# A change to a kernel

A Trainium2 kernel in Tile. Each change is traced through the code before it is run; then its result is given, and at the end why.

## The inputs

From the reference program:

~~~python
D_MODEL = 1024
BATCH = 1
SEQ = 512
DEPTH = 2
GRID_W = 64
CTX_LEN = 256
HEAD_DIM = 64
H_ATT = 6
H_KV = 2
H_RET = 4
H_SSD = 6
SSD_GROUPS = 2
SSD_STATE = 128
SSD_CONV = 5
D_ATT = H_ATT * HEAD_DIM
D_KV = H_KV * HEAD_DIM
D_RET = H_RET * HEAD_DIM
D_SSD = H_SSD * HEAD_DIM
D_XBC = D_SSD + 2 * SSD_GROUPS * SSD_STATE
D_MIX = D_ATT + D_RET + D_SSD
D_FF = 4 * D_MODEL
IN_SPLITS = (D_ATT, D_KV, D_KV, D_RET, D_RET, D_RET, D_RET, D_SSD, D_XBC, 2 * H_SSD)
D_IN = sum(IN_SPLITS)
Q_BLOCK = 128
CHUNK = 128
ROPE_THETA = 10000.0
EPS = 1e-6
F32 = jnp.float32
kernel_name = 'hybrid_parallel_heads_dit_block'
_first_inputs = setup_inputs
_narrow_inputs = setup_inputs
~~~

The reference program's inputs, by name, type and shape:

~~~text
x: float32 [1, 512, 1024]
c: float32 [1, 1024]
ctx: float32 [1, 256, 1024]
c_ctx: float32 [1024]
w_mod: float32 [2, 1024, 6144]
b_mod: float32 [2, 6144]
norm_g: float32 [2, 4, 1024]
w_in: float32 [2, 1024, 2956]
w_out: float32 [2, 1024, 1024]
q_norm_g: float32 [2, 64]
k_norm_g: float32 [2, 64]
ret_decay_logit: float32 [2, 2, 4]
ret_gn_g: float32 [2, 256]
ret_gn_b: float32 [2, 256]
ssd_conv_w: float32 [2, 5, 896]
ssd_conv_b: float32 [2, 896]
ssd_dt_bias: float32 [2, 2, 6]
ssd_a_log: float32 [2, 2, 6]
ssd_d: float32 [2, 6]
ssd_norm_g: float32 [2, 384]
w_ff1: float32 [2, 1024, 4096]
w_ff2: float32 [2, 4096, 1024]
~~~

## The kernel

This version passes the check below. Parts that the changes do not touch are left out, as marked.

~~~python
from contextlib import ExitStack
import numpy as np
import concourse.bass as bass
import concourse.tile as tile
from concourse import mybir
from concourse._compat import with_exitstack
F32 = mybir.dt.float32
F32R = mybir.dt.float32r
F16 = mybir.dt.float16
I32 = mybir.dt.int32
BF16 = mybir.dt.bfloat16
AF = mybir.ActivationFunctionType
ALU = mybir.AluOpType
AX = mybir.AxisListType
PSUM = bass.MemoryType.PSUM
DRAM = bass.MemoryType.DRAM
D = 1024
SEQ = 512
CTX = 256
TOK = SEQ + CTX
DEPTH = 2
KC = D // 128
FF = 4 * D
GRID_W = 64
THETA = 10000.0
EPS = 1e-6
C_ID, C_TU, C_TL, C_COS, C_SIN, C_END = 0, 128, 256, 384, 640, 896
REL = 256
QA, KA, VA, QR, KR, VR, GR, Z0, XBC, DT0 = 0, 384, 512, 640, 896, 1152, 1408, 1664, 2048, 2944
R_B, R_G, R_CW, R_CB, R_SG, R_END = 0, 48, 80, 115, 122, 125
P_QG, P_KG, P_DTB, P_AL, P_RD, P_SD, P_END = 0, 64, 128, 140, 152, 160, 166
# ... lines 32 to 52 left out
def bc(ap, axis, n):
    a = ap.unsqueeze(axis)
    shape = list(a.shape)
    shape[axis] = n
    return a.broadcast_to(shape)
def run(gen, n=99):
    for _ in range(n):
        if next(gen, 0) == 0:
            break
# ... lines 62 to 91 left out
):
    nc = tc.nc
    V, S, G, T = nc.vector, nc.scalar, nc.gpsimd, nc.tensor
    def dump(name, ap):
        if dbg is not None and name in dbg:
            nc.sync.dma_start(dbg[name], ap)
    cp = ctx.enter_context(tc.tile_pool(name="cp", bufs=1))
    sm = ctx.enter_context(tc.tile_pool(name="sm", bufs=2))
    wp = ctx.enter_context(tc.tile_pool(name="wp", bufs=1))
    pp = ctx.enter_context(tc.tile_pool(name="pp", bufs=2, space=PSUM))
    dp = ctx.enter_context(tc.tile_pool(name="dp", bufs=1, space=DRAM))
    def pA(shape, name):
        return pp.tile(shape, F32, tag="pa", name=name)
    def pB(shape, name):
        return pp.tile(shape, F32, tag="pb", name=name)
    def pC(shape, name):
        return pp.tile(shape, F32, tag="pc", name=name)
    ident = cp.tile([128, 128], F32, name="ident")
    nc.sync.dma_start(ident, cst_d[:, C_ID : C_ID + 128])
    sel = cp.tile([128, 4], F32, name="sel")
# ... lines 112 to 115 left out
    for n in (2, 4):
        grp[n] = cp.tile([128, n], F32, name=f"grp{n}")
# ... lines 118 to 120 left out
    epsc = cp.tile([128, 1], F32, name="epsc")
    G.memset(epsc, EPS)
    onehot = cp.tile([128, 12], F32R, name="onehot")
    V.tensor_tensor(onehot, ident[:, 0:12], ident[:, 32:44], ALU.add)
    def transpose(o, i):
        T.transpose(o, i, ident[: i.shape[0], : i.shape[0]])
    def rsqrt(y, xin, n, use):
        h = sm.tile([128, n], F32, tag=f"rh_{use}", name="rq_h", bufs=2 if use in ("x", "qk") else 1)
        t = sm.tile([128, n], F32, tag=f"rt_{use}", name="rq_t", bufs=2 if use in ("x", "qk") else 1)
        i = t.bitcast(I32)
        V.tensor_single_scalar(i, xin.bitcast(I32), 1, ALU.arith_shift_right)
        V.tensor_scalar(y.bitcast(I32), i, -1.0, float(0x5F3759DF), ALU.mult, ALU.add)
        V.tensor_scalar(h, xin, -0.5, None, ALU.mult)
        for _ in range(3):
            if n == 1:
                V.scalar_tensor_tensor(t, y, h, y, ALU.mult, ALU.mult)
            else:
                V.tensor_tensor(t, y, y, ALU.mult)
                V.tensor_tensor(t, t, h, ALU.mult)
            V.scalar_tensor_tensor(y, t, 1.5, y, ALU.add, ALU.mult)
    def rsqrt_mean(y, ssum, use, D=D, n=1):
        h = sm.tile([128, n], F32, tag=f"mh_{use}", name="rm_h", bufs=3 if n == 1 else 1)
        t = sm.tile([128, n], F32, tag=f"mt_{use}", name="rm_t", bufs=3 if n == 1 else 1)
        S.activation(t, ssum, AF.Sqrt, scale=1.0 / D, bias=epsc)
        V.tensor_scalar(h, ssum, -0.5 / D, -0.5 * EPS, ALU.mult, ALU.add)
        V.reciprocal(y, t)
        if n == 1:
            V.scalar_tensor_tensor(t, y, h, y, ALU.mult, ALU.mult)
        else:
            V.tensor_tensor(t, y, y, ALU.mult)
            V.tensor_tensor(t, t, h, ALU.mult)
        V.scalar_tensor_tensor(y, t, 1.5, y, ALU.add, ALU.mult)
    def softplus(y, xin, n):
        e = sm.tile([128, n], F32, tag="sp_e", name="sp_e", bufs=1)
        s = sm.tile([128, n], F32, tag="sp_s", name="sp_s", bufs=1)
        q = sm.tile([128, n], F32, tag="sp_q", name="sp_q", bufs=1)
# ... lines 157 to 168 left out
    def wraw(src, shape, name):
        r = wp.tile([128, 1024], F32, tag="wr", name=f"wr_{name}", bufs=3)
        v = r[:, : shape[1] * shape[2]].rearrange("p (a b) -> p a b", a=shape[1])
        for s_ap, c0, n0 in src:
            nc.sync.dma_start(v[:, :, c0 : c0 + n0], s_ap)
        return v
    def wunit(src, shape, name, lo_eng=None, pool=None):
        h = (pool or wp).tile([128, 2144 if pool is None else 2048], F32R, tag="wh", name=f"wh_{name}", bufs=2 if name[:2] == "o1" and pool else 1 if pool else 3)
        l = (pool or wp).tile([128, 2144 if pool is None else 2048], F32R, tag="wl", name=f"wl_{name}", bufs=2 if name[:2] == "o1" and pool else 1 if pool else 3)
# ... lines 178 to 187 left out
    def wcols(w, k0, cols):
        return lambda a0, an: [(krows(w, k0 + a0, an, c, n), o, n) for c, o, n in cols]
    def krows(w, k0, kn, c0, cn):
        return w[k0 * 128 : (k0 + kn) * 128, c0 : c0 + cn].rearrange("(k p) n -> p k n", p=128)
    crow = sm.tile([R_END, 128], F32, tag="prow", name="crow", bufs=1)[0:16]
# ... lines 193 to 196 left out
    craw = sm.tile([128, 16], F32, tag="craw", name="craw")
    cth = sm.tile([128, 16], F32, tag="cth", name="cth")
    S.activation(craw, cps, AF.Copy, scale=0.5)
    S.activation(cth, craw, AF.Tanh)
    csil = cp.tile([128, KC, 2], F32, name="csil")
    V.scalar_tensor_tensor(csil.rearrange("p k v -> p v k"), cth.rearrange("p (v k) -> p v k", v=2), 1.0,
                           craw.rearrange("p (v k) -> p v k", v=2), ALU.add, ALU.mult)
    chl = cp.tile([128, KC, 4], F32R, name="chl")
    V.tensor_copy(chl[:, :, 0:4:2], csil)
    V.tensor_tensor(chl[:, :, 1:4:2], csil, chl[:, :, 0:4:2].bitcast(F32), ALU.subtract)
    grow = [dp.tile([2, 2, D], F32, name=f"grow{l}") for l in range(DEPTH)]
    pcol = [cp.tile([128, R_END], F32, name=f"pcol{l}") for l in range(DEPTH)]
    abc = [cp.tile([128, 4, KC, 2], F32, name=f"abc{l}") for l in range(DEPTH)]
    def load_pcol(l):
        r = sm.tile([R_END, 128], F32, tag="prow", name=f"prow{l}", bufs=1)
# ... lines 212 to 224 left out
    def mod_cols(l, sec, q, nrow):
# ... lines 226 to 233 left out
        t = sm.tile([128, 2, 4], F32, tag="mc_t", name=f"mc{l}_{sec}")
# ... lines 235 to 239 left out
        else:
            u = sm.tile([128, 4, 4], F32, tag="mc_u", name=f"mu{l}_{sec}")
# ... lines 242 to 251 left out
        else:
# ... lines 253 to 255 left out
            r = sm.tile([R_END, 128], F32, tag="prow", name=f"grow{l}_{sec}", bufs=1)[:8]
# ... lines 257 to 260 left out
    def mod_exact(l, sec, raw, row):
        q = pB([2, 512], f"mq{l}_{sec}")
        for k in range(KC):
            v = raw(f"m{l}_{sec}_{k}")
            nc.sync.dma_start(v, w_mod[l, k * 128 : (k + 1) * 128, sec * 512 : (sec + 1) * 512])
            T.matmul(q, csil[:, k, :], v, start=k == 0, stop=k == KC - 1)
            yield
        r = row([2, 512], f"mr{l}_{sec}")
        S.activation(r, q, AF.Copy)
        mod_cols(l, sec, r, 2)
    def mod_whole(l, sec, row):
        q = pB([2, 512], f"mq{l}_{sec}")
        for u in range(4):
            r = wraw(wcols(w_mod[l], 0, [(sec * 512, 0, 512)])(2 * u, 2), (128, 2, 512), f"m{l}_{sec}_{u}")
            for k in range(2):
                T.matmul(q, csil[:, 2 * u + k, :], r[:, k], start=u + k == 0, stop=u + k == 4)
            if u == 3:
                r = row([2, 512], f"mr{l}_{sec}")
                S.activation(r, q, AF.Copy)
            yield
        mod_cols(l, sec, r, 2)
# ... lines 282 to 318 left out
    def cond_cols(n):
        m = 128 // n
        K = D // m
        r = sm.tile([R_END, 128], F32, tag="prow", name="crow_g", bufs=1)
# ... lines 323 to 327 left out
        a = sm.tile([128, 2 * K], F32, tag=f"cg_a{n}", name="cg_a", bufs=1)
        t = sm.tile([128, 2 * K], F32, tag="cg_t", name="cg_t", bufs=1)
        S.activation(a, q, AF.Copy, scale=0.5)
# ... lines 331 to 333 left out
    def mod_groups(secs, acc, cs):
        n = len(secs)
        m = 128 // n
        for k in range(D // m):
            if k % 2 == 0:
                r2 = wp.tile([128, 1024], F32, tag="wr", name=f"wr_mg{secs[0][0]}_{secs[0][1]}_{k}", bufs=3).rearrange(
# ... lines 340 to 355 left out
        r = sm.tile([128, 2, 4, n], F32, tag="mg_r", name=f"mg{secs[0][0]}_{secs[0][1]}", bufs=1)
# ... lines 357 to 360 left out
    def gate_row(pool, l, which, stream):
        g = pool.tile([128, D], F32, tag="gate", name=f"gr{l}{which}{stream}")
        nc.sync.dma_start(g, grow[l][which, stream].partition_broadcast(128))
        return g
    def norm_stat(src, junk, root=True):
        ss = sm.tile([128, 1], F32, tag="nss", name="nss", bufs=3)
        rs = sm.tile([128, 1], F32, tag="nrs", name="nrs", bufs=3)
        S.activation(junk, src, AF.Square, accum_out=ss)
        if root:
            rsqrt_mean(rs, ss, "n")
            return rs
        V.tensor_scalar(ss, ss, 1.0 / D, EPS, ALU.mult, ALU.add)
        rsqrt(rs, ss, 1, "x")
        return rs
    def modulate(q, xv, tt, l, which, hT, lo_eng=None, ks=(0, KC), cut=KC // 2):
        st = 0 if tt < 4 else 1
        for k in range(*ks):
            A = abc[l][:, 2 * which, k, st : st + 1]
            B = abc[l][:, 2 * which + 1, k, st : st + 1]
# ... lines 380 to 387 left out
    def norm_tile(src, xh, tt, l, which, hT, lo_eng=None, half_bank=None):
        rs = norm_stat(src, xh)
        S.activation(xh, src, AF.Copy, scale=rs)
        if half_bank:
            q = [half_bank([128, 4, 128], f"nps{j}") for j in range(2)]
            q = [q[k // 4][:, k % 4, :] for k in range(KC)]
        else:
            q = pA([128, KC, 128], "nps")
            q = [q[:, k, :] for k in range(KC)]
        for k in range(KC):
            transpose(q[k], xh[:, k * 128 : (k + 1) * 128])
        modulate(q, xh.rearrange("p (k t) -> p k t", k=KC), tt, l, which, hT, lo_eng)
    def mm3(o, a, b, first, last):
        T.matmul(o, a[0], b[0], start=first, stop=False)
        T.matmul(o, a[0], b[1], start=False, stop=False)
        T.matmul(o, a[1], b[0], start=False, stop=last)
    xmid = [dp.tile([TOK, D], F32, name=f"xmid{l}") for l in range(DEPTH)]
    xend = dp.tile([TOK, D], F32, name="xend")
    def rows(ap, tt):
        return ap[tt * 128 : (tt + 1) * 128, :]
    def x_in(l, tt):
        if l == 0:
            return rows(x[0], tt) if tt < 4 else rows(xctx[0], tt - 4)
        return rows(xend, tt)
    def tiles(pool, name, n=6):
        return (pool.tile([128, n, KC, 128], F32R, tag="bigh", name=f"{name}_h"),
                pool.tile([128, n, KC, 128], F32R, tag="bigl", name=f"{name}_l"))
    def big(pool, name, ntok=TOK):
        return (pool.tile([128, KC, ntok], F32R, tag="bigh", name=f"{name}_h"),
                pool.tile([128, KC, ntok], F32R, tag="bigl", name=f"{name}_l"))
    def kv_unit(l):
        return wunit(wcols(w_in[l], 0, [(KA, 0, 256), (DT0, 256, 12)]), (128, 8, 268), f"kv{l}")
    def xbc_unit(l, js, eng=None):
        n = 128 * len(js)
        return wunit(wcols(w_in[l], 0, [(XBC + js[0] * 128, 0, n)]), (128, 8, n), f"xbc{l}{js[0]}", eng)
    def mixers(l, mp, hT, alloc_mix, kvw=None):
        wc = l < DEPTH - 1
        NQ = 6 if wc else 4
        NT = NQ * 128
        t3 = lambda shape, name, dt=F32: mp.tile(shape, dt, tag="t3", name=f"{name}{l}", bufs=4)
        u3 = lambda shape, name, dt=F32: mp.tile(shape, dt, tag="u3", name=f"{name}{l}", bufs=6)
        n9 = lambda shape, name, dt=F32: mp.tile(shape, dt, tag="n9", name=f"{name}{l}", bufs=2)
        m6 = lambda shape, name, dt=F32: mp.tile(shape, dt, tag="m6", name=f"{name}{l}", bufs=3)
        s1 = lambda shape, name, dt=F32: mp.tile(shape, dt, tag="s1", name=f"{name}{l}", bufs=3)
        par = pars[l]
        cst = mp.tile([128, C_END - C_TU], F32, tag="cst", name=f"cst{l}")
# ... lines 434 to 438 left out
        rel = mp.tile([128, REL], F32, tag="rel", name=f"rel{l}")
        nc.sync.dma_start(rel, rel_d)
        qad = dp.tile([TOK, 384], F32, name=f"qad{l}")
        kad = dp.tile([TOK, 128], F32, name=f"kad{l}")
        vad = dp.tile([TOK, 128], F32, name=f"vad{l}")
        qrd = dp.tile([TOK, 256], F32, name=f"qrd{l}")
        krd = dp.tile([TOK, 256], F32, name=f"krd{l}")
        vrd = dp.tile([TOK, 256], F32, name=f"vrd{l}")
        sgd = dp.tile([TOK, 256], F32, name=f"sgd{l}")
        szd = dp.tile([TOK, 384], F32, name=f"szd{l}")
        ssdd = dp.tile([TOK, 384], F32, name=f"ssdd{l}")
        attd = dp.tile([384, TOK], F32, name=f"attd{l}")
        tv = lambda d, n=6: d[0 : n * 128].rearrange("(t p) c -> p t c", p=128)
        v3 = lambda ap: ap.rearrange("p (h d) -> p h d", d=64)
        v4 = lambda ap: ap.rearrange("p (h x d) -> p h x d", x=2, d=32)
        hh, hl = hT
        def tm_group(name, n, cols, nt, consume, banks=(pB,), us=None):
            us = us or [wunit(wcols(w_in[l], 4 * u, cols), (128, 4, n), f"{name}{l}{u}", G if name == "qa" else None) for u in range(2)]
            for tt in range(nt):
                q = banks[tt % len(banks)]([128, 512], f"{name}p{l}{tt}")
                for k in range(KC):
                    u, i = divmod(k, KC // len(us))
                    mm3(q[:, :n], (hh[:, tt, k, :], hl[:, tt, k, :]), (us[u][0][:, i, :], us[u][1][:, i, :]), k == 0, k == KC - 1)
                consume(tt, q)
                yield
        def stage(n, name):
            return mp.tile([128, 512], F32, tag="st", name=f"st_{name}{l}", bufs=3)[:, :n]
        def rope(st, t, nh):
            t2 = s1([128, 384], "rp")[:, : nh * 64]
            sv = sinv[:, t].rearrange("p (x d) -> p x d", x=2)
            G.tensor_tensor(v4(t2)[:, :, :, 0:16], v4(st)[:, :, :, 16:32], bc(sv[:, :, 0:16], 1, nh), ALU.mult)
            G.tensor_tensor(v4(t2)[:, :, :, 16:32], v4(st)[:, :, :, 0:16], bc(sv[:, :, 16:32], 1, nh), ALU.mult)
            G.tensor_tensor(v3(st), v3(st), bc(cosv[:, t], 1, nh), ALU.mult)
            G.tensor_tensor(st, st, t2, ALU.add)
        def qk_norm(q, st, t, nh, goff, ms=None):
            n = nh * 64
            late = ms is not None
            if not late:
                ms = sm.tile([128, 8], F32, tag="qk_m", name="qk_m")[:, :nh]
                rs = sm.tile([128, 8], F32, tag="qk_r", name="qk_r")[:, :nh]
# ... lines 479 to 489 left out
        dtr = cp.tile([128, 6, 12], F32, tag="dtr", name=f"dtr{l}")
        kvr = {}
        kvt = m6([128, 6, 256], "kvt")
        def c_kv(t, q):
            if t % 3 == 0 and l == 0:
                kvr[t // 3] = kvt[:, t : t + 3, :]
            elif t % 3 == 0:
                kvr[t // 3] = wp.tile([128, D], F32, tag="wr", name=f"kvr{l}{t}", bufs=3)[:, 0:768].rearrange(
                    "p (t c) -> p t c", t=3)
            S.activation(kvr[t // 3][:, t % 3, :], q[:, 0:256], AF.Copy)
            V.tensor_tensor(dtr[:, t, :], q[:, 256:268], par[:, P_DTB : P_DTB + 12], ALU.add)
# ... lines 501 to 505 left out
        def kv_post():
            for i in range(2):
# ... lines 508 to 511 left out
                ms = sm.tile([128, 3, 2], F32, tag="km", name=f"km{l}{i}")
                rs = sm.tile([128, 3, 2], F32, tag="kr", name=f"kr{l}{i}")
# ... lines 514 to 524 left out
        def mod_secs(*secs):
            if l == 0:
                for s in secs:
                    yield from (mod_whole if s in (6,7,8,9,) else mod_split)(0, s, lambda shape, name: mp.tile([128, 512], F32, tag="fcol", name=name)[: shape[0]])
        def chain(*gens):
            for g in gens:
                yield from g
        mods_gen = mod_secs(*range(4, 10))
        dtv = mp.tile([128, 6, 12], F32, tag="dtv", name=f"dtv{l}")
        la = mp.tile([128, 6, 12], F32, tag="la", name=f"la{l}")
        fcol = mp.tile([128, 512], F32, tag="fcol", name=f"fcol{l}")[:, :384].rearrange("p (t c) -> p t c", t=6)
        wst = mp.tile([128, 6, 12], F32, tag="wst", name=f"wst{l}")
        dec = mp.tile([128, 6, 12], F32, tag="dec", name=f"dec{l}")
        expf = mp.tile([128, 6, 12], F32, tag="expf", name=f"expf{l}")
        ncol = mp.tile([128, 6, 12], F32, tag="ncol", name=f"ncol{l}")
        frow = u3([128, TOK], "frow", F32R)
        def decays():
            softplus(dtv.rearrange("p a b -> p (a b)"), dtr.rearrange("p a b -> p (a b)"), 72)
            ea = sm.tile([128, 12], F32, tag="ea", name=f"ea{l}")
# ... lines 544 to 567 left out
        BT, CT = {}, {}
# ... lines 569 to 608 left out
        for js in ((3, 4), (5, 6), (0, 1), (2,)):
            h, lo = kvw[1] if js[0] == 3 and len(kvw) > 1 else xbc_unit(l, js)
            for i, j in enumerate(js):
# ... lines 612 to 615 left out
                if j == 5:
                    decays()
        y_tok = n9([128, 6, 384], "y_tok")
        gfb = {}
        def ssd_mask(g):
            q = pA([128, 6, 128], f"G{l}{g}")
            for t in range(NQ):
                T.matmul(q[:, t, :], BT[g][:, tcol(t) : tcol(t) + 128], CT[g][:, tcol(t) : tcol(t) + 128], start=True, stop=True)
            gfb[g] = m6([128, 2, 6, 128], f"gfb{g}")
            V.tensor_tensor(gfb[g][:, 0, :NQ], q[:, :NQ], bc(triu, 1, NQ), ALU.mult)
            V.tensor_tensor(gfb[g][:, 1, :NQ], q[:, :NQ], gfb[g][:, 0, :NQ], ALU.subtract)
        mats = {}
        def ssd_head_a(h):
            g = h // 3
            gf = gfb[g]
            a = t3([128, 6, 128], f"a{h}")
            for d in range(2):
                r = 6 * d + h
                qf = pA([128, 6, 128], f"F{l}{h}{d}")
                qv = qf.rearrange("p a b -> p (a b)")
                oh = onehot[:, r : r + 1].broadcast_to([128, 128])
                T.matmul(qv[:, 0:512], oh, frow[:, 0:512], start=True, stop=True)
                if wc:
                    T.matmul(qv[:, 512:768], oh, frow[:, 512:768], start=True, stop=True)
                for t in range(NQ):
                    if d == 0:
                        S.activation(a[:, t, :], qf[:, t, :], AF.Identity, bias=ncol[:, t, r : r + 1])
                    else:
                        V.scalar_tensor_tensor(a[:, t, :], qf[:, t, :], ncol[:, t, r : r + 1], a[:, t, :], ALU.add, ALU.min)
            S.activation(a[:, :NQ], a[:, :NQ], AF.Exp)
            tb = t3([128, 6, 128], f"tb{h}")
            G.tensor_tensor(tb[:, :NQ], gf[:, 1, :NQ], bc(dtv[:, :NQ, 6 + h], 2, 128), ALU.mult)
            for t in range(NQ):
                V.scalar_tensor_tensor(tb[:, t, :], gf[:, 0, t, :], dtv[:, t, h : h + 1], tb[:, t, :], ALU.mult, ALU.add)
            G.tensor_tensor(tb[:, :NQ], tb[:, :NQ], a[:, :NQ], ALU.mult)
            mats[h] = tb
        def ssd_head_b(h):
            o = 64 * (h % 2)
            xc = slice((h // 2) * 128, (h // 2 + 1) * 128)
            for t0, t1 in ((0, 4), (4, 6))[: 2 if wc else 1]:
                q = pC([128, t1 - t0, 128], f"yi{l}{h}{t0}")
                for t in range(t0, t1):
                    T.matmul(q[:, t - t0, :], mats[h][:, t, :], xs_tok[:, t, xc], start=True, stop=True)
                yv = y_tok[:, t0:t1, h * 64 : (h + 1) * 64]
                V.tensor_tensor(yv, yv, q[:, :, o : o + 64], ALU.add)
        sst = [mp.tile([128, 6, 64], F32, tag=f"S{d}", name=f"S{l}{d}") for d in range(2)]
        orders = ([4, 5, 0, 1, 2, 3], [5, 4, 3, 2, 1, 0])
        def ssd_state(i):
            for d in range(2):
# ... lines 665 to 668 left out
                if i < 5:
                    vw = s1([128, 6, 64], "vw")
                    V.tensor_tensor(vw, v3(xs_tok[:, t]), bc(wst[:, t, hs], 2, 64), ALU.mult)
                if i > 0 and (wc or t < 4):
                    q = pC([128, 6, 64], f"in{l}{d}{i}")
                    for g in range(2):
                        T.matmul(f2(q[:, 3 * g : 3 * g + 3, :]), CT[g][:, tcol(t) : tcol(t) + 128],
                                 f2(st[:, 3 * g : 3 * g + 3, :]), start=True, stop=True)
                    yv = v3(y_tok[:, t])
                    for h in range(6):
                        V.scalar_tensor_tensor(yv[:, h, :], q[:, h, :], expf[:, t, 6 * d + h : 6 * d + h + 1], yv[:, h, :],
                                               ALU.mult, ALU.add)
                if i < 5:
                    q = pC([128, 6, 64], f"ds{l}{d}{i}")
                    for g in range(2):
                        T.matmul(f2(q[:, 3 * g : 3 * g + 3, :]), b_tok[:, t, g * 128 : (g + 1) * 128],
# ... lines 685 to 691 left out
        qss = mp.tile([128, 6, 6], F32, tag="qss", name=f"qss{l}")
        qrs = mp.tile([128, 6, 6], F32, tag="qrs", name=f"qrs{l}")
        G.memset(qss, 1.0)
        def c_qa(t, q):
            st = stage(384, f"qa{t}")
            qk_norm(q[:, 0:384], st, t, 6, P_QG, qss[:, t, :])
            nc.sync.dma_start(tv(qad)[:, t, :], st)
        def c_krv(t, q):
            st = stage(512, f"krv{t}")
            S.activation(st, q, AF.Copy)
            if t < 4:
                rope(st[:, 0:256], t, 4)
            nc.sync.dma_start(tv(krd)[:, t, :], st[:, 0:256])
            nc.sync.dma_start(tv(vrd)[:, t, :], st[:, 256:512])
        def c_qg(t, q):
            st = stage(512, f"qg{t}")
            th = s1([128, 384], f"th{t}")[:, 0:256]
            S.activation(st[:, 0:256], q[:, 0:256], AF.Copy)
            S.activation(th, q[:, 256:512], AF.Tanh, scale=0.5)
            S.activation(st[:, 256:512], q[:, 256:512], AF.Copy, scale=0.5)
            V.scalar_tensor_tensor(st[:, 256:512], th, 1.0, st[:, 256:512], ALU.add, ALU.mult)
            nc.sync.dma_start(tv(sgd)[:, t, :], st[:, 256:512])
            if t < 4:
                rope(st[:, 0:256], t, 4)
            nc.sync.dma_start(tv(qrd)[:, t, :], st[:, 0:256])
        def c_z(t, q):
            st = stage(384, f"zt{t}")
            hz = s1([128, 384], f"zh{t}")
            S.activation(st, q[:, 0:384], AF.Tanh, scale=0.5)
            S.activation(hz, q[:, 0:384], AF.Copy, scale=0.5)
            V.scalar_tensor_tensor(st, st, 1.0, hz, ALU.add, ALU.mult)
            nc.sync.dma_start(tv(szd)[:, t, :], st)
        fill = chain(tm_group("qa", 384, [(QA, 0, 384)], NQ, c_qa), tm_group("z", 384, [(Z0, 0, 384)], NQ, c_z))
        ssd_mask(0)
        ssd_head_a(0)
        ssd_mask(1)
        nf = [1, 1, 1, 1, 1, 1, 1, 1, 1, 1, 1, 1] if wc else [1, 1, 1, 1, 1, 1, 1, 1, 1, 1, 1, 1]
        for h in range(6):
            run(fill, nf[2 * h])
            if h < 5:
                ssd_head_a(h + 1)
            run(fill, nf[2 * h + 1])
            ssd_state(h)
            if h == 0:
                for t in range(NQ):
                    (G, V)[t % 2].tensor_tensor(v3(y_tok[:, t]), v3(xs_tok[:, t]), bc(par[:, P_SD : P_SD + 6], 2, 64), ALU.mult)
            ssd_head_b(h)
        run(fill)
        ssq = sm.tile([128, 6], F32, tag="ssq", name=f"ssq{l}")
        rq = sm.tile([128, 6], F32, tag="rqs", name=f"rqs{l}")
        G.memset(ssq, 1.0)
        for t in range(NQ):
            sz = s1([128, 384], f"sz{t}")
            nc.sync.dma_start(sz, tv(szd)[:, t, :])
            yv = y_tok[:, t, :]
            G.tensor_tensor(yv, yv, sz, ALU.mult)
            S.activation(sz, yv, AF.Square, accum_out=ssq[:, t : t + 1])
        V.tensor_scalar(ssq, ssq, 1.0 / 384, EPS, ALU.mult, ALU.add)
        rsqrt(rq, ssq, 6, "ssd")
        for t in range(NQ):
            S.activation(y_tok[:, t, :], y_tok[:, t, :], AF.Copy, scale=rq[:, t : t + 1])
        nc.sync.dma_start(tv(ssdd, NQ), y_tok[:, :NQ, :])
        def dup_T(d, h, nt, nm):
            dd = t3([128, 6, 2, 64], f"dd{nm}")
            for j in range(2):
                nc.sync.dma_start(dd[:, :nt, j, :], tv(d, nt)[:, :, h * 64 : (h + 1) * 64])
            q = pA([128, TOK], f"dT{nm}{l}")
            for t in range(nt):
                transpose(q[:, t * 128 : (t + 1) * 128], dd[:, t].rearrange("p a b -> p (a b)"))
            return q[:, : nt * 128]
        def stack_k(d, h, nm):
            q = dup_T(d, h, 6, f"k{nm}")
            k1 = u3([128, TOK], f"k1{nm}", F32R)
            S.activation(k1, q, AF.Copy, scale=0.125)
            V.scalar_tensor_tensor(k1[64:128], q[64:128], 0.125, k1[64:128].bitcast(F32), ALU.mult, ALU.subtract)
            return k1
        def split_q(d, h, nm):
            q = dup_T(d, h, NQ, f"q{nm}")
            qh = u3([128, TOK], f"qh{nm}", F32R)
            ql = u3([128, TOK], f"ql{nm}", F32R)
            S.activation(qh[:, :NT], q, AF.Copy)
            V.tensor_tensor(ql[:, :NT], q, qh[:, :NT].bitcast(F32), ALU.subtract)
            return qh, ql
        vraw = t3([128, 6, 128], "vraw")
        nc.sync.dma_start(vraw, tv(vad))
        vat = n9([128, 6, 2, 128], "vat", F32R)
        vr4 = vraw.rearrange("p t (h d) -> p t h d", d=64)
# ... lines 779 to 781 left out
        qsv = qss.rearrange("p a b -> p (a b)")
        V.tensor_scalar(qsv, qsv, 1.0 / 64, EPS, ALU.mult, ALU.add)
        rsqrt(qrs.rearrange("p a b -> p (a b)"), qsv, 36, "qa")
        def att_prep(h):
            if h % 3 == 0:
                ak[h // 3] = stack_k(kad, h // 3, f"a{h // 3}")
            aq[h] = split_q(qad, h, f"a{h}")
        def att_head(h):
            hk = h // 3
            k1 = ak[hk]
            qh, ql = aq[h]
            den = sm.tile([128, 6], F32, tag="den", name=f"den{l}{h}")
            mx = sm.tile([128, 6], F32, tag="mx", name=f"mx{l}{h}")
            odd = h % 2
            main, other = (slice(64, 128), slice(0, 64)) if odd else (slice(0, 64), slice(64, 128))
            for tp in range(NQ // 2):
                k0, nk = (0, 6) if tp < 2 else (4, 2)
                PT = [m6([128, 2, 3, 256], f"PT{h}{tp}{i}", F32R) for i in range(2 if nk == 6 else 1)]
                for t in (2 * tp, 2 * tp + 1):
                    qc = slice(t * 128, (t + 1) * 128)
                    q = pA([128, nk * 128], f"s{l}{h}{t}")
                    for b0 in range(0, nk * 128, 512):
                        b1 = min(b0 + 512, nk * 128)
                        kk = k1[:, k0 * 128 + b0 : k0 * 128 + b1]
                        T.matmul(q[:, b0:b1], qh[:, qc], kk, start=True, stop=False)
                        T.matmul(q[:, b0:b1], ql[:, qc], kk, start=False, stop=True)
                    V.tensor_reduce(mx[:, t : t + 1], q, AX.X, ALU.max, negate=True)
                    p = t3([128, nk, 128], f"P{h}{t}")
                    pf = p.rearrange("p a b -> p (a b)")
                    V.tensor_tensor(mx[:, t : t + 1], mx[:, t : t + 1], qrs[:, t, h : h + 1], ALU.mult)
                    S.activation(pf, q, AF.Exp, bias=mx[:, t : t + 1], scale=qrs[:, t, h : h + 1], accum_out=den[:, t : t + 1])
                    V.reciprocal(den[:, t : t + 1], den[:, t : t + 1])
                    if t % 2:
                        S.activation(pf, pf, AF.Copy, scale=den[:, t : t + 1])
                    else:
                        V.tensor_scalar(pf, pf, den[:, t : t + 1], None, ALU.mult)
                    dc = slice((t % 2) * 128, (t % 2 + 1) * 128)
                    for i in range(len(PT)):
                        n = min(nk, 3)
                        q2 = pC([128, n, 128], f"pt{l}{h}{t}{i}")
                        for kt in range(n):
                            transpose(q2[:, kt, :], p[:, 3 * i + kt, :])
                        S.activation(PT[i][:, 0, :n, dc], q2, AF.Copy)
                        V.tensor_tensor(PT[i][:, 1, :n, dc], q2, PT[i][:, 0, :n, dc].bitcast(F32), ALU.subtract)
                o = pC([128, 256], f"pv{l}{h}{tp}")
                for kt in range(nk):
                    for j in range(2):
                        T.matmul(o, vat[:, k0 + kt, hk, :], PT[kt // 3][:, j, kt % 3, :], start=kt == 0 and j == 0,
                                 stop=kt == nk - 1 and j == 1)
                f = s1([128, 256], f"fo{h}{tp}")[main]
                S.activation(f, o[other], AF.Copy)
                V.tensor_tensor(f, f, o[main], ALU.add)
                nc.sync.dma_start(attd[h * 64 : (h + 1) * 64, tp * 256 : (tp + 1) * 256], f)
                yield
        lg = sm.tile([128, 8], F32, tag="lg", name=f"lg{l}")
        ng = sm.tile([128, 8], F32, tag="ng", name=f"ng{l}")
        nlg = sm.tile([128, 8], F32, tag="nlg", name=f"nlg{l}")
        lgc = sm.tile([128, 4], F32, tag="lgc", name=f"lgc{l}", bufs=1)
        g128 = sm.tile([128, 4], F32, tag="g128", name=f"g128{l}", bufs=1)
        kwt = sm.tile([128, 4, 2], F32, tag="kwt", name=f"kwt{l}", bufs=1)
# ... lines 842 to 845 left out
        V.tensor_copy(lgc[64:128], lg[64:128, 4:8])
        S.activation(g128, lgc, AF.Exp, scale=128.0)
        V.tensor_scalar(kwt[:, :, 0], lg[:, 0:4], rel[:, 127:128], None, ALU.mult)
        V.tensor_scalar(kwt[:, :, 1], nlg[:, 4:8], rel[:, 0:1], None, ALU.mult)
# ... lines 850 to 852 left out
        def ret_decay(h):
            W = n9([128, 2304], f"W{h}")
            V.tensor_scalar(W[:, 256:384], rel[:, 0:128], nlg[:, 4 + h : 5 + h], None, ALU.mult)
            V.scalar_tensor_tensor(W[:, 0:128], rel[:, 0:128], lg[:, h : h + 1], W[:, 256:384], ALU.mult, ALU.min)
            S.activation(W[:, 0:128], W[:, 0:128], AF.Exp)
            S.activation(W[:, 128:256], rel[:, 128:256], AF.Exp, scale=lgc[:, h : h + 1])
            rw[h] = W
        def ret_prep(h):
            W = rw[h]
            dup = [t3([128, 6, 2, 64], f"dd{i}r{h}") for i in "kq"]
            for dd, d, nt in ((dup[0], krd, 6), (dup[1], qrd, NQ)):
                for j in range(2):
                    nc.sync.dma_start(dd[:, :nt, j, :], tv(d, nt)[:, :, h * 64 : (h + 1) * 64])
            kw = W[:, 1152:1920].rearrange("p (t x d) -> p t x d", t=6, x=2)
            G.tensor_tensor(kw, dup[0], bc(bc(kwt[:, h], 1, 6), 3, 64), ALU.mult)
# ... lines 868 to 874 left out
            q2 = u3([128, TOK], f"q2{h}")
            S.activation(kT[:, :NT], ps[0][0:64, :NT], AF.Copy, scale=0.125)
            S.activation(qT[:, :NT], ps[1][0:64, :NT], AF.Copy)
            t128 = lambda ap: ap[:, :NT].rearrange("p (t c) -> p t c", c=128)
# ... lines 879 to 881 left out
        def ret_head(h):
            kT, kw = rk[h]
            qT, q2 = rqq[h]
            W = rw[h]
# ... lines 886 to 889 left out
            R = W[:, 384:1152].rearrange("p (t c) -> p t c", t=6)
            for t0, t1 in ((0, 4), (4, 6))[: 2 if wc else 1]:
                q = pC([128, t1 - t0, 128], f"rs{l}{h}{t0}")
                for t in range(t0, t1):
                    ts = slice(t * 128, (t + 1) * 128)
                    T.matmul(q[:, t - t0], kT[:, ts], qT[:, ts], start=True, stop=True)
                V.tensor_tensor(R[:, t0:t1], q, bc(W[:, 0:128], 1, t1 - t0), ALU.mult)
            ds = pC([128, 6, 64], f"rd{l}{h}")
            for t in range(6):
                T.matmul(ds[:, t], kw[:, t].rearrange("p a b -> p (a b)"), v[:, t], start=True, stop=True)
            yield
            st = mp.tile([128, 6, 64], F32, tag=f"S{h % 2}", name=f"rst{l}{h}")
# ... lines 902 to 911 left out
            yield
            y = pB([128, 6, 64], f"ry{l}{h}")
            for t in range(NQ):
                T.matmul(y[:, t], R[:, t], v[:, t], start=True, stop=False)
# ... lines 916 to 919 left out
            var = sm.tile([128, 6], F32, tag="var", name=f"var{l}{h}")[:, :NQ]
            rs = sm.tile([128, 6], F32, tag="grs", name=f"grs{l}{h}")[:, :NQ]
            S.activation(sq, y[:, :NQ], AF.Square)
            V.tensor_reduce(var, sq, AX.X, ALU.add)
            if True and h == 3:
                rsqrt_mean(rs, var, "gn", 64, NQ)
            else:
                V.tensor_scalar(var, var, 1.0 / 64, EPS, ALU.mult, ALU.add)
                rsqrt(rs, var, NQ, "gn")
            d = ry[pr][:, :NQ, h % 2, :]
            V.tensor_tensor(d, y[:, :NQ], bc(rs, 2, 64), ALU.mult)
# ... lines 931 to 934 left out
        def ret_gain(h):
            hs = slice(h * 64, (h + 1) * 64)
            gb = s1([128, 2, 64], f"gb{h}")
            for i, ap in enumerate((ret_gn_g[l], ret_gn_b[l])):
                nc.sync.dma_start(gb[:, i], ap[hs].partition_broadcast(128))
            a, b = (ryt[h % 2][:, c : c + 384].rearrange("p (t d) -> p t d", d=64)[:, :NQ] for c in (768, 1152))
            nc.sync.dma_start(a, tv(sgd, NQ)[:, :, hs])
            G.tensor_tensor(b, a, bc(gb[:, 1], 1, NQ), ALU.mult)
            G.tensor_tensor(a, a, bc(gb[:, 0], 1, NQ), ALU.mult)
            gs[h] = (a, b)
        def centre_v(h):
            v = vrr[:, :, h * 64 : (h + 1) * 64]
            mu = sm.tile([128, 6], F32, tag="mu", name=f"mu{l}{h}")
            V.tensor_reduce(mu, v, AX.X, ALU.add)
            V.tensor_scalar(mu, mu, 1.0 / 64, None, ALU.mult)
            V.tensor_tensor(v, v, bc(mu, 2, 64), ALU.subtract)
        def put(kc, q, scale=None, lo_eng=None):
            hi = mh[:, kc, :NT]
            S.activation(hi, q, AF.Copy, scale=1.0 if scale is None else scale)
            if scale is None:
                (lo_eng or V).tensor_tensor(ml[:, kc, :NT], q, hi.bitcast(F32), ALU.subtract)
            else:
                V.scalar_tensor_tensor(ml[:, kc, :NT], q, scale, hi.bitcast(F32), ALU.mult, ALU.subtract)
        def put_tok(kc, f):
            q = pA([128, TOK], f"sT{l}{kc}")
            for t in range(NQ):
                transpose(q[:, t * 128 : (t + 1) * 128], f[:, t, :])
            put(kc, q[:, :NT], None if kc < 5 else pcol[l][:, R_SG + kc - 5 : R_SG + kc - 4])
        def put_ssd(j):
            f = t3([128, 6, 128], f"fr{j}")
            nc.sync.dma_start(f[:, :NQ], tv(ssdd, NQ)[:, :, j * 128 : (j + 1) * 128])
            put_tok(5 + j, f)
        def put_att(j):
            f = t3([128, TOK], f"fa{j}")
            nc.sync.dma_start(f[:, :NT], attd[j * 128 : (j + 1) * 128, :NT])
            put(j, f[:, :NT], None, G)
        fill = chain(tm_group("krv", 512, [(KR, 0, 512)], 6, c_krv, (pB, pC)),
                     tm_group("qg", 512, [(QR, 0, 256), (GR, 256, 256)], NQ, c_qg), mods_gen)
        att_prep(0)
        for h in range(6):
            if h < 5:
                att_prep(h + 1)
            else:
                ret_decay(0)
            for _ in att_head(h):
                run(fill, 1)
        mixT = alloc_mix()
        mh, ml = mixT
        vrr = m6([128, 6, 256], "vrr")
        nc.sync.dma_start(vrr, tv(vrd))
        ret_prep(0)
        centre_v(0)
# ... lines 987 to 990 left out
        for h in range(4):
            if h == (3, 2)[l] and l in (0,1,):
                wpre = wout_units(l, (0,))
            if h == (3, 3)[l] and wpre:
                wo = wout_begin(l, mixT, wpre, 6)
            if h < 3:
                ret_decay(h + 1)
                ret_prep(h + 1)
                centre_v(h + 1)
            for i, _ in enumerate(ret_head(h)):
                run(fill, 5)
                if i == 1:
                    ret_gain(h)
                if i in (0,2) and puts:
                    puts.pop(0)()
                run(wo, 2)
        run(fill)
        run(wo)
        return mixT, wpre
    WO_ORDER = [5, 6, 7, 0, 1, 2, 3, 4]
    def wout_unit(l, half, u, pool=None):
        return wunit(wcols(w_out[l], 4 * u, [(half * 512, 0, 512)]), (128, 4, 512), f"o{l}{half}{u}", None, pool)
    def wout_units(l, halves):
        us = {(half, u): wout_unit(l, half, u) for half in halves for u in ((1, 0) if half == 0 else (1,))}
        return us, [None, None], [0, 0]
    def wout_part(mixT, us, q, half, k, cols, first, last):
        mh, ml = mixT
        h, lo = us[half, k // 4]
        mm3(q, (mh[:, k, cols], ml[:, k, cols]), (h[:, k % 4, :], lo[:, k % 4, :]), first, last)
    def wout_begin(l, mixT, pre, n):
        us, q, done = pre
        for i in range(n):
            half, j = divmod(i, 6)
            if i == 0:
                t = pA([128, 2, 512], f"op{l}0")
                q[:] = [t[:, 0], t[:, 1]]
            wout_part(mixT, us, q[half], half, WO_ORDER[j], slice(0, 128), j == 0, False)
            done[half] = j + 1
            yield
    def wout_phase(l, cpool, mixT, h2T):
        NQ = 6 if l < DEPTH - 1 else 4
        mixT, wpre = mixT
        us, q0, done = wpre or ({}, [None, None], [0, 0])
        for half in range(2):
            for u in (1, 0):
                if (half, u) not in us:
                    us[half, u] = wout_unit(l, half, u, cpool if half == 1 and (u == 0 or l == 1) else None)
        for tt in range(NQ):
            cols = slice(tt * 128, (tt + 1) * 128)
# ... lines 1040 to 1043 left out
            for half in range(2):
                d = done[half] if tt == 0 else 0
                q.append(q0[half] if tt == 0 and q0[0] is not None else (pB, pC)[tt % 2]([128, 512], f"op{l}{half}{tt}"))
                for i in range(d, KC):
                    wout_part(mixT, us, q[half], half, WO_ORDER[i], cols, i == 0, i == KC - 1)
            last = tt == NQ - 1
            if last:
                pre = ff_begin(l, h2T)
            sandwich(cpool, q, g1, x_in(l, tt), rows(xmid[l], tt), tt, l, 1, h2T, V, 2, pC if last else None)
        for i in range(2, len(pre[1])):
            ff1_part(pre[1][i], h2T, pre[0][i // 2], i % 2, 0, 256)
        return pre
    def sandwich(pool, o, gate, xsrc, xdst, tt, nl, nwhich, hT, eng, bufs=2, half_bank=None, geng=None):
        xt = pool.tile([128, D], F32, tag="xt", name="xt", bufs=bufs)
        t = pool.tile([128, D], F32, tag="tt", name="tt", bufs=bufs)
        nc.sync.dma_start(xt, xsrc)
        geng = geng or V
        junk = pool.tile([128, 512], F32, tag="junk", name="junk", bufs=2)
        ss = sm.tile([128, 2], F32, tag="oss", name="oss", bufs=3)
        rs = sm.tile([128, 1], F32, tag="ors", name="ors", bufs=3)
        hv = (slice(0, 512), slice(512, 1024))
        for j in range(2):
            S.activation(junk, o[j], AF.Square, accum_out=ss[:, j : j + 1])
        for j in range(2):
            geng.tensor_tensor(t[:, hv[j]], o[j], gate[:, hv[j]], ALU.mult)
        V.tensor_tensor(ss[:, 0:1], ss[:, 0:1], ss[:, 1:2], ALU.add)
        rsqrt_mean(rs, ss[:, 0:1], "o")
        for cs in hv if hT is None and tt == SEQ // 128 - 1 else (slice(0, D),):
            V.scalar_tensor_tensor(xt[:, cs], t[:, cs], rs, xt[:, cs], ALU.mult, ALU.add)
            nc.sync.dma_start(xdst[:, cs], xt[:, cs])
        if hT is not None:
            norm_tile(xt, t, tt, nl, nwhich, hT, eng, half_bank)
    def load_w1(l, b, v, eng=None):
        return wunit(wcols(w_ff1[l], 0, [(b * 512 + v * 256, 0, 256)]), (128, 8, 256), f"f{l}{b}{v}", eng)
    def ff1_part(q, h2T, w, fc, t0, t1):
        hh, hl = h2T
        wh, wl = w
        fs = slice(fc * 128, (fc + 1) * 128)
        ts = slice(t0 // 128, t1 // 128)
        qv = q[:, t0:t1].rearrange("p (t c) -> p t c", c=128)
        for k in range(KC):
            mm3(qv, (wh[:, k, fs], wl[:, k, fs]), (hh[:, ts, k, :], hl[:, ts, k, :]), k == 0, k == KC - 1)
# ... lines 1086 to 1098 left out
    def ff_phase(l, fp, h2T, pre, alloc_next):
        wc = l < DEPTH - 1
        NQ = 6 if wc else 4
        NT = NQ * 128
        kvw = []
        acc = [fp.tile([128, D], F32, tag="acc", name=f"acc{l}{t}", bufs=NQ) for t in range(NQ)]
        NB = FF // 512
        w1, qpre = pre
        secs = [[(0, 10), (0, 11)]] + [[(1, s + i) for i in range(4)] for s in range(0, 12, 4)] if wc else []
        ga = lambda m, s: fp.tile([128, 2, 512], F32, tag="ga", name=f"ga{m}_{s}", bufs=2)
        cs = {n: cond_cols(n) for n in (2, 4)} if wc else None
        mods_gen = (y for s in secs for y in mod_groups(s, ga(*s[0]), cs[len(s)]))
        for b in range(NB):
# ... lines 1112 to 1114 left out
            for v in range(2):
                w = (w1[v] if v < len(w1) else load_w1(l, 0, 1)) if b == 0 else w1 if v == 0 else load_w1(l, b, 1)
                for fc in range(2):
# ... lines 1118 to 1125 left out
                    uh = fp.tile([128, NT], F32R, tag="uh", name=f"uh{l}", bufs=4)
                    ul = fp.tile([128, NT], F32R, tag="ul", name=f"ul{l}", bufs=4)
                    r = fp.tile([128, D], F32, tag="xt", name=f"r{l}", bufs=3)[:, :NT]
# ... lines 1129 to 1138 left out
            def ff2(tt, fpart):
                cols = slice(tt * 128, (tt + 1) * 128)
                if tt not in qs:
                    qs[tt] = [P([128, 512], f"f2{l}{b}{tt}{half}") for half, P in enumerate((pB, pC))]
                for half in range(2):
                    ns = slice(half * 512, (half + 1) * 512)
                    for f in fpart:
                        mm3(qs[tt][half], (uu[f][0][:, cols], uu[f][1][:, cols]),
                            (w2[f // 2][0][:, f % 2, ns], w2[f // 2][1][:, f % 2, ns]), f == 0, f == 3)
# ... lines 1148 to 1176 left out
    def load_par(l):
        pars[l] = cp.tile([128, P_END], F32, tag="par", name=f"par{l}")
        for o, n, ap in (
            (P_QG, 64, q_norm_g[l]),
            (P_KG, 64, k_norm_g[l]),
            (P_DTB, 12, dt_bias[l].rearrange("a b -> (a b)")),
            (P_AL, 12, a_log[l].rearrange("a b -> (a b)")),
            (P_RD, 8, ret_decay[l].rearrange("a b -> (a b)")),
            (P_SD, 6, ssd_d[l]),
        ):
            nc.sync.dma_start(pars[l][:, o : o + n], ap.partition_broadcast(128))
    def start(mp, hT):
        raws = [lambda name, tag=tag, n=n: mp.tile([128, 776], F32, tag=tag, name=name, bufs=n)[:, :512]
                for tag, n in (("u3", 6), ("t3", 4))]
        acc = mp.tile([128, 1536], F32, tag="m6", name="acc_m", bufs=3)[:, :1024].rearrange("p (s n) -> p s n", s=2)
        def weave(a, b):
            for _ in a:
                next(b, None)
                yield
            yield from b
        row = lambda shape, name: mp.tile([128, 512], F32, tag="fcol", name=name)[: shape[0]]
        def gens():
            yield from mod_exact(0, 0, raws[0], row)
            yield from weave(mod_exact(0, 2, raws[0], row), mod_sums(0, 1, acc, raws[1]))
            yield from mod_exact(0, 3, raws[1], row)
        gemv = gens()
        kvw = []
        big9 = [mp.tile([128, 2304], F32, tag="n9", name=f"x9{i}", bufs=2) for i in range(2)]
        big6 = [mp.tile([128, 1536], F32, tag="m6", name=f"x6{i}", bufs=3) for i in range(2)]
        xT = [b[:, o : o + D] for b, o in ((big9[0], 0), (big9[0], D), (big9[1], 0), (big9[1], D), (big6[0], 0), (big6[1], 0))]
        ss = sm.tile([128, 6], F32, tag="xss", name="xss", bufs=1)
        rs = sm.tile([128, 6], F32, tag="xrs", name="xrs", bufs=1)
# ... lines 1209 to 1238 left out
    L = ExitStack()
    pa = L.enter_context(tc.tile_pool(name="pa", bufs=1))
    hT = tiles(pa, "h0")
    with tc.tile_pool(name="m0", bufs=1, side="right") as mp:
# ... lines 1243 to 1245 left out
    R = ExitStack()
    pr = R.enter_context(tc.tile_pool(name="pr", bufs=1, side="right"))
    h2T = tiles(pr, "h20")
    with tc.tile_pool(name="c0", bufs=1) as cpool:
# ... lines 1250 to 1253 left out
    with tc.tile_pool(name="f0", bufs=1) as fp:
        hT, kvw = ff_phase(0, fp, h2T, pre, lambda: tiles(pr, "h1"))
    dump("h1", hT[0].bitcast(F32))
    with tc.tile_pool(name="m1", bufs=1) as mp:
        mixT = mixers(1, mp, hT, lambda: big(pr, "mix1", SEQ), kvw)
    dump("mix1", mixT[0][0].bitcast(F32))
    L = ExitStack()
    pa = L.enter_context(tc.tile_pool(name="pa1", bufs=1))
    h2T = tiles(pa, "h21", 4)
    with tc.tile_pool(name="c1", bufs=1) as cpool:
        pre = wout_phase(1, cpool, mixT, h2T)
    R.close()
    with tc.tile_pool(name="f1", bufs=1, side="right") as fp:
        ff_phase(1, fp, h2T, pre, None)
    L.close()
_INS = ["x", "c", "ctx", "c_ctx", "w_mod", "b_mod", "norm_g", "w_in", "w_out", "q_norm_g", "k_norm_g",
        "ret_decay_logit", "ret_gn_g", "ret_gn_b", "ssd_conv_w", "ssd_conv_b", "ssd_dt_bias", "ssd_a_log",
        "ssd_d", "ssd_norm_g", "w_ff1", "w_ff2"]
def kernel(**inputs):
# ... lines 1273 to 1279 left out
    aps = [nc.dram_tensor(n, a.shape, mybir.dt.from_np(a.dtype), kind="ExternalInput").ap() for n, a in arrays.items()]
    o = nc.dram_tensor("out_0_dram", (1, SEQ, D), F32, kind="ExternalOutput").ap()
# ... lines 1282 to 1286 left out
~~~

## The check

Each version is built for the chip and then run in the instruction-level simulator with its race detector on. The run must end, and the outputs must be finite and agree with the reference within bounds. A version can fail by a data race, a semaphore race, a deadlock, NaN or inf, wrong values, a read of memory that it has not written, or a refusal by the build. The simulator fills memory that was never written with NaN and refuses most reads of bytes that still belong to an earlier tile. Tile gives a tile its slot at its first write; tiles of one tag take their slots in the order in which the code first writes them, while other ready work may be reordered; a deadlock over slots is found when the kernel is built.

## Change 1, to the kernel above

~~~diff
--- before.py
+++ after.py
@@ -721,7 +721,9 @@
             S.activation(hz, q[:, 0:384], AF.Copy, scale=0.5)
             V.scalar_tensor_tensor(st, st, 1.0, hz, ALU.add, ALU.mult)
             nc.sync.dma_start(tv(szd)[:, t, :], st)
-        fill = chain(tm_group("qa", 384, [(QA, 0, 384)], NQ, c_qa), tm_group("z", 384, [(Z0, 0, 384)], NQ, c_z))
+        krv = tm_group("krv", 512, [(KR, 0, 512)], 6, c_krv)
+        z = tm_group("z", 384, [(Z0, 0, 384)], NQ, c_z)
+        fill = chain(tm_group("qa", 384, [(QA, 0, 384)], NQ, c_qa), z if l == 0 else (next(krv) for _ in range(0)))
         ssd_mask(0)
         ssd_head_a(0)
         ssd_mask(1)
@@ -737,20 +739,23 @@
                     (G, V)[t % 2].tensor_tensor(v3(y_tok[:, t]), v3(xs_tok[:, t]), bc(par[:, P_SD : P_SD + 6], 2, 64), ALU.mult)
             ssd_head_b(h)
         run(fill)
-        ssq = sm.tile([128, 6], F32, tag="ssq", name=f"ssq{l}")
-        rq = sm.tile([128, 6], F32, tag="rqs", name=f"rqs{l}")
-        G.memset(ssq, 1.0)
-        for t in range(NQ):
-            sz = s1([128, 384], f"sz{t}")
-            nc.sync.dma_start(sz, tv(szd)[:, t, :])
-            yv = y_tok[:, t, :]
-            G.tensor_tensor(yv, yv, sz, ALU.mult)
-            S.activation(sz, yv, AF.Square, accum_out=ssq[:, t : t + 1])
-        V.tensor_scalar(ssq, ssq, 1.0 / 384, EPS, ALU.mult, ALU.add)
-        rsqrt(rq, ssq, 6, "ssd")
-        for t in range(NQ):
-            S.activation(y_tok[:, t, :], y_tok[:, t, :], AF.Copy, scale=rq[:, t : t + 1])
-        nc.sync.dma_start(tv(ssdd, NQ), y_tok[:, :NQ, :])
+        def ssd_gate():
+            ssq = sm.tile([128, 6], F32, tag="ssq", name=f"ssq{l}")
+            rq = sm.tile([128, 6], F32, tag="rqs", name=f"rqs{l}")
+            G.memset(ssq, 1.0)
+            for t in range(NQ):
+                sz = s1([128, 384], f"sz{t}")
+                nc.sync.dma_start(sz, tv(szd)[:, t, :])
+                yv = y_tok[:, t, :]
+                G.tensor_tensor(yv, yv, sz, ALU.mult)
+                S.activation(sz, yv, AF.Square, accum_out=ssq[:, t : t + 1])
+            V.tensor_scalar(ssq, ssq, 1.0 / 384, EPS, ALU.mult, ALU.add)
+            rsqrt(rq, ssq, 6, "ssd")
+            for t in range(NQ):
+                S.activation(y_tok[:, t, :], y_tok[:, t, :], AF.Copy, scale=rq[:, t : t + 1])
+            nc.sync.dma_start(tv(ssdd, NQ), y_tok[:, :NQ, :])
+        if l == 0:
+            ssd_gate()
         def dup_T(d, h, nt, nm):
             dd = t3([128, 6, 2, 64], f"dd{nm}")
             for j in range(2):
@@ -968,16 +973,18 @@
             f = t3([128, TOK], f"fa{j}")
             nc.sync.dma_start(f[:, :NT], attd[j * 128 : (j + 1) * 128, :NT])
             put(j, f[:, :NT], None, G)
-        fill = chain(tm_group("krv", 512, [(KR, 0, 512)], 6, c_krv, (pB, pC)),
-                     tm_group("qg", 512, [(QR, 0, 256), (GR, 256, 256)], NQ, c_qg), mods_gen)
+        qg = tm_group("qg", 512, [(QR, 0, 256), (GR, 256, 256)], NQ, c_qg)
+        fill = chain(krv, qg, mods_gen) if l == 0 else chain(z, krv, qg)
         att_prep(0)
         for h in range(6):
             if h < 5:
                 att_prep(h + 1)
             else:
                 ret_decay(0)
-            for _ in att_head(h):
+            for i, _ in enumerate(att_head(h)):
                 run(fill, 1)
+                if l and h * 2 + i == 5:
+                    ssd_gate()
         mixT = alloc_mix()
         mh, ml = mixT
         vrr = m6([128, 6, 256], "vrr")
~~~

### Trace

1. The diff, in its order.
   - Hunk 1: `krv` and `z` become generators made early. `krv` loses `(pB, pC)` and uses the default `(pB,)`. The SSD-phase `fill` is qa+z for layer 0, and qa plus an empty generator for layer 1. Touches tags `pb`, `wh`/`wl`, `st`, `s1`.
   - Hunk 2: the SSD gate becomes `ssd_gate()`, called at once only for `l == 0`. Touches `ssq`, `rqs`, `s1`, `y_tok` (tag `n9`), and DRAM `szd`, `ssdd`.
   - Hunk 3: the attention-phase `fill` is `krv, qg, mods_gen` for layer 0 and `z, krv, qg` for layer 1. `ssd_gate()` is called in layer 1 when `h * 2 + i == 5`. Touches `szd`, `krd`, `vrd`, `qrd`, `sgd`.

2. Do the generator objects behave? `(next(krv) for _ in range(0))` has no trips, so it never advances `krv`. `tm_group` contains `yield`, so no weight unit is loaded before its first `next`. `run` breaks only when `next(gen, 0) == 0`; a bare `yield` gives None, which is not 0. One `next` therefore means one token tile through `consume(tt, q)`. `c_krv` and `c_z` are defined above the hunk. This closes.

3. Does layer 0 keep its results? `NQ = 6`. The SSD phase gives qa 6 and z 6 steps over 12 calls of `run(fill, 1)`, then a full `run(fill)`. `ssd_gate()` then reads all six tiles of `szd`. Attention has 6 heads with 3 yields each, 18 steps, while krv 6 + qg 6 = 12. Both `krd` and `qrd` are complete before `ret_prep(0)`. The only difference is that krv takes `pb` instead of alternating with `pc`.

4. Is that bank change legal? `q = banks[tt % len(banks)]([128, 512], ...)` is 2048 bytes per partition, one bank. Tag `pb` has 2 buffers, and each q is consumed by `S.activation(st, q, AF.Copy)` before the generator yields. Less alternation costs time only. No slot cycle appears in it.

5. Layer 1, SSD phase: `NQ = 4`. qa has 4 steps. `run(fill, 1)` is called 12 times; from the fifth on, the chain is exhausted and returns 0. `qad` tiles 0..3 are written before `att_prep(0)` reads `tv(d, nt)` with nt = 4. z has not started, and the gate is not called here. Nothing printed between the SSD loop and attention reads `ssdd` or `szd`.

6. Does the deferred gate see all of `szd`? For layer 1, `att_head` yields `NQ // 2 = 2` times. The call comes at h = 2, i = 1, after that trip's `run(fill, 1)`, the sixth. Steps 1..4 were z tiles 0..3; steps 5 and 6 were krv tiles 0 and 1. The gate reads `tv(szd)[:, t, :]` for t = 0..3, all issued earlier in the code. Tile orders each read after its write. This closes.

7. Does late use of `y_tok` block a slot? `n9` has 2 buffers. `y_tok` holds one, `vat` takes the next. The following `n9` tile is `W0` from `ret_decay(0)`, called at h = 5. The last reader of `y_tok`, the DMA to `ssdd` in the gate, is written at h = 2, so the slot is free by then. The gate's `s1` tiles are short-lived: load, multiply, square. `c_z` adds `hz` in `s1` and `st` in its own tag, both released by their own consumers. No cycle.

8. Are the operands legal? The gate runs `G.tensor_tensor(yv, yv, sz, ALU.mult)` on SBUF tiles only, so GpSimd stays clear of PSUM. The other instructions are unchanged in operands.

9. Does the slot of `mixT` in layer 1 collide with late projections? `hT` is `tiles(pr, "h1")` and `mixT` is `big(pr, "mix1", SEQ)`, both tags `bigh`/`bigl` with one buffer. `mixT` gets its slot at its first write, in `put`. Any projection still reading `hh`, `hl` must be able to run before that write. This raises the question of how many projection steps are left after attention.

10. Counting them in layer 1: the attention loop gives 6 heads × 2 = 12 steps.
    - steps 1..4: z tiles 0..3
    - steps 5..10: krv tiles 0..5
    - steps 11..12: qg tiles 0 and 1

    qg tiles 2 and 3 remain. Before the change the same 12 steps covered krv 6 + qg 4 = 10, so all of qg was done. For the slot of step 9: the leftovers run at the first `run(fill, 5)` inside `ret_head(0)`, before `puts.pop(0)()`. The contents of lines 987 to 990 are left out. No printed line places a `put` earlier.

11. Who reads the output of the missing tiles before then? After the loop come `mixT = alloc_mix()`, `vrr`, its DMA from `vrd`, then `ret_prep(0)`. `vrd` and `krd` are complete at step 10. `ret_prep(0)` has `(dup[1], qrd, NQ)` and issues, for j = 0 and 1, `nc.sync.dma_start(dd[:, :nt, j, :], tv(d, nt)[:, :, h * 64 : (h + 1) * 64])` with nt = 4. That reads rows 0..511 of `qrd1`. `c_qg` writes them with `nc.sync.dma_start(tv(qrd)[:, t, :], st[:, 0:256])`, and only t = 0 and 1 have been traced, rows 0..255. Rows 256..511 have no writer at this point.

12. Could Tile still order the write first? Tile takes dependencies from the traced sequence. The writes of tiles 2 and 3 are traced after the read, so they become write-after-read and wait for it. No `run(fill)` stands between the attention loop and `ret_prep(0)`; the drain comes after the retention loop. Nor do earlier bytes stand in: `qrd` is a separate DRAM tile named `qrd1`, and layer 0 wrote `qrd0`. The read meets bytes never written, which the simulator holds as NaN.

13. Remaining places. `ret_prep(1)` runs at the start of the trip h = 1, after `run(fill, 5)` in `ret_head(0)` has finished qg, so it reads a full `qrd`. `ret_gain(0)` reads `sgd` at i = 1, after those five steps at i = 0, so it is complete too. Only head 0's read is early.

14. Weighing: the generators, gate, banks and `n9` slots close. The certain fault, on every schedule, is in layer 1: `ret_prep(0)` loads token tiles 2 and 3 of `qrd1` before anything has written them. The data would then be NaN in the retention queries of head 0, so a NaN report is the nearby alternative label. The forecast is that the check fails first on a read of never-written memory.

Verdict before the run: it reads memory that it has not written, or goes out of bounds (chance of passing: 3 in 100).

### Result

The version produced NaN or inf.

~~~text
NonfiniteError: qrd1_9762 has 16384 nan elements, 50%
~~~

## Trying a fix

Steps 10 to 12 found this fault. The name `qrd1` is layer 1's `qrd`. Each load of `qrd` in `ret_prep(0)` takes 512 x 64 = 32768 elements. The 16384 NaN elements, 50%, are 256 rows x 64, the two unwritten qg tiles.

~~~diff
--- before.py
+++ after.py
@@ -986,4 +986,6 @@
                 if l and h * 2 + i == 5:
                     ssd_gate()
+        if l:
+            run(fill)
         mixT = alloc_mix()
         mh, ml = mixT
~~~

In layer 1 the drain issues qg tiles 2 and 3 before `ret_prep(0)`, so all 512 rows of `qrd1` have writers. It also precedes every write of `mixT`. Layer 0 keeps its spread of `mods_gen`, and z and the gate stay deferred. Two more uses each of `pb`, `st` and `s1` come earlier, with no new allocation. The remaining risk is a fault in the deferred gate or a slot order resting on left-out lines. Chance of passing: 90 in 100.

The patched version passed the check.

The run confirms that draining `fill` in layer 1 before `ret_prep(0)` cures the fault; the patched version was not run on a chip. The deferred z and gate stay. Given up is the interleaving of qg tiles 2 and 3: change 1 issued them among the steps of `ret_head(0)`, and the patch issues them together after the last attention trip. A second step in two of the attention trips would also do by count, untested. The forecast's "Two more uses each" is false for `s1`: `th` and `rope`'s tile make four.

## Why change 1 failed

A read of a DRAM tile is ordered only after the writes of the bytes it reads that the code issues before it; a write of those bytes issued later can only follow the read. `tm_group` issues one token tile per step, so the calls of `run` made before the first reader must cover the steps that produce what it reads and every step chained ahead of them. Here qg tiles 2 and 3 were issued only at the first `run(fill, 5)` of the retention loop, after the read, and the full `run(fill)` stands later still.

Before the change, z ran in the SSD phase, and layer 1's 12 attention calls covered krv 6 + qg 4 = 10. By the code, a chip would be harmed too: head 0, and by the printed lines head 1, would take half their queries from whatever bytes lay there (not run).

The trace in hindsight. The forecast was right on the cause. The report came as NaN, though, so step 14's closing words "the check fails first on a read of never-written memory" miss the form; its own "nearby alternative" is what the message shows. Steps 10 and 11 decided it. Step 12 assumed that a separate DRAM tile holds no older bytes; the message settles it as NaN. Step 13 is false: `ret_prep(h + 1)` stands in the trip of `h`, before that trip's `ret_head(h)`, so `ret_prep(1)` runs in the trip h = 0, ahead of the first `run(fill, 5)`. By the printed lines head 1's read of `qrd1` is early too, not only head 0's; the drain before both covers it. Steps 7 and 9 leaned on left-out lines for slots. The patched version keeps the deferred gate and the single bank tag, which supports steps 4 and 7. In layer 1 it leaves no projection step after `alloc_mix()`, so it does not test the leftovers of steps 9 and 10.

To carry over. When producer steps are moved between `fill` chains that a fixed number of `run` calls advances, count steps against calls for each layer up to the first reader, since a full drain placed after that reader does not protect it.
